# A change to a kernel

A Trainium2 kernel in raw Bass. Each change is traced through the code before it is run; then its result is given, and at the end why.

## The inputs

From the reference program:

~~~python
D_MODEL = 1024
BATCH = 1
SEQ = 512
DEPTH = 2
N_A_LAYERS = DEPTH // 2
N_B_LAYERS = DEPTH - N_A_LAYERS
D_FF = 2816
RMS_EPS = 1e-6
RWKV_HEAD_DIM = 64
RWKV_HEADS = D_MODEL // RWKV_HEAD_DIM
D_DECAY_LORA = 64
D_AAA_LORA = 64
D_MV_LORA = 32
D_GATE_LORA = 64
GN_EPS = 64e-5
DIL_GROUPS = ((128, 1), (512, 4), (2048, 16))
N_GROUPS = len(DIL_GROUPS)
ATTN_HEAD_DIM = 64
ATTN_HEADS = D_MODEL // ATTN_HEAD_DIM
Q_WIDTH = N_GROUPS * ATTN_HEADS * ATTN_HEAD_DIM
NEG_INF = -1e30
kernel_name = "rwkv7_yoco_dilated_macaron"
_drawn_inputs = setup_inputs
def setup_inputs(seed: int = 0) -> dict:
    key = jax.random.key(seed)
    ks = iter(jax.random.split(key, 40))
    f32 = jnp.float32
    D, F, NA, NB = D_MODEL, D_FF, N_A_LAYERS, N_B_LAYERS
    H, N = RWKV_HEADS, RWKV_HEAD_DIM
    def nrm(shape, scale):
        return jax.random.normal(next(ks), shape, f32) * scale
    def gain(shape):
        return 1.0 + nrm(shape, 0.02)
    def unif(shape, lo, hi):
        return jax.random.uniform(next(ks), shape, f32, lo, hi)
    return {
        "x": nrm((BATCH, SEQ, D), 1.0),
        "ffn_norm": gain((DEPTH, 2, D)),
        "ffn_w_in": nrm((DEPTH, 2, D, 2 * F), D ** -0.5),
        "ffn_w_out": nrm((DEPTH, 2, F, D), F ** -0.5),
        "mix_norm": gain((DEPTH, D)),
        "rwkv_mu": unif((NA, 6, D), 0.0, 1.0),
        "rwkv_w_rkv": nrm((NA, 3, D, D), D ** -0.5),
        "rwkv_w0": unif((NA, D), -5.0, -1.0),
        "rwkv_w1": nrm((NA, D, D_DECAY_LORA), D ** -0.5),
        "rwkv_w2": nrm((NA, D_DECAY_LORA, D), 0.1 * D_DECAY_LORA ** -0.5),
        "rwkv_a0": nrm((NA, D), 0.1),
        "rwkv_a1": nrm((NA, D, D_AAA_LORA), D ** -0.5),
        "rwkv_a2": nrm((NA, D_AAA_LORA, D), 0.5 * D_AAA_LORA ** -0.5),
        "rwkv_v0": 1.0 + nrm((NA - 1, D), 0.1),
        "rwkv_v1": nrm((NA - 1, D, D_MV_LORA), D ** -0.5),
        "rwkv_v2": nrm((NA - 1, D_MV_LORA, D), 0.5 * D_MV_LORA ** -0.5),
        "rwkv_g1": nrm((NA, D, D_GATE_LORA), D ** -0.5),
        "rwkv_g2": nrm((NA, D_GATE_LORA, D), D_GATE_LORA ** -0.5),
        "rwkv_k_k": 0.85 + nrm((NA, D), 0.05),
        "rwkv_k_a": 1.0 + nrm((NA, D), 0.05),
        "rwkv_r_k": nrm((NA, H, N), 0.1),
        "rwkv_ln_w": gain((NA, D)),
        "rwkv_ln_b": nrm((NA, D), 0.02),
        "rwkv_w_o": nrm((NA, D, D), D ** -0.5),
        "kv_norm": gain((D,)),
        "w_kv": nrm((D, 2 * Q_WIDTH), D ** -0.5),
        "k_norm": gain((N_GROUPS, ATTN_HEAD_DIM)),
        "attn_w_q": nrm((NB, D, Q_WIDTH), D ** -0.5),
        "q_norm": gain((NB, N_GROUPS, ATTN_HEAD_DIM)),
        "attn_w_o": nrm((NB, ATTN_HEADS * ATTN_HEAD_DIM, D), (ATTN_HEADS * ATTN_HEAD_DIM) ** -0.5),
    }
def setup_inputs(seed=0):
    import zlib
    import numpy as np
    out = dict(_drawn_inputs(seed))
    spreads = {}
    factors = {'ffn_norm': 3.323,
     'mix_norm': 2.884,
     'rwkv_w1': 8.0,
     'rwkv_w2': 8.0,
     'rwkv_k_k': 3.06,
     'rwkv_ln_w': 5.329,
     'rwkv_ln_b': 5.223,
     'kv_norm': 8.0,
     'k_norm': 8.0,
     'q_norm': 8.0}
    for name, (base, spread) in spreads.items():
        noise = np.random.default_rng([zlib.crc32(name.encode()), seed]).standard_normal(out[name].shape)
        drawn = base * np.exp(spread * noise) if base else spread * noise
        out[name] = __import__('jax').numpy.asarray(drawn.astype(out[name].dtype))
    for name, factor in factors.items():
        out[name] = (out[name] * factor).astype(out[name].dtype)
    return out
~~~

## The kernel

This version passes the check below. Parts that the changes do not touch are left out, as marked.

~~~python
from contextlib import ExitStack
import numpy as np
import concourse.bass as bass
from concourse import mybir
F32 = mybir.dt.float32
F32R = mybir.dt.float32r
ALU = mybir.AluOpType
ACT = mybir.ActivationFunctionType
AX = mybir.AxisListType
BF16 = mybir.dt.bfloat16
NEG = -1e30
P = 128
SLOTS = 4
LEAD = SLOTS - 1
# ... lines 15 to 25 stand in the diff
    _, T, D = x_in.shape
    KT = D // P
    FF = a["ffn_w_out"].shape[2]
    FT = FF // P
    TB = T // P
# ... lines 31 to 36 left out
    with ctx:
# ... lines 38 to 42 left out
        bank = [ctx.enter_context(nc.psum_tensor(f"bank{i}", [P, 512], F32)) for i in range(8)]
        def tensors(stack, **shapes):
            return [stack.enter_context(nc.sbuf_tensor(n, [P, *sh], dt)) for n, (sh, dt) in shapes.items()]
        CH, HD = 64, 64
        NC, UNITS = T // CH, 2 * TB
        x, w_hi, ident, ones, par, stat = tensors(
            ctx, x=((KT, T), F32), w_hi=((SLOTS, CHUNK), F32R), ident=((P,), F32), ones=((P,), F32),
            par=((232,), F32), stat=((4, 16), F32))
        with ExitStack() as c:
            am, inv_x, inv_g = tensors(c, am=((2, UNITS, 4 * P), F32), inv_x=((2, 4, P), F32), inv_g=((2, 4, P), F32))
# ... lines 53 to 55 left out
        with ExitStack() as c:
            xg_hi, xg_lo, hid_hi, hid_lo, gate, up = tensors(
                c, xg_hi=((KT, T), F32R), xg_lo=((KT, T), F32R), hid_hi=((FT, T), F32R), hid_lo=((FT, T), F32R),
                gate=((2, T), F32), up=((2, T), F32))
        with ExitStack() as c:
            x_rows, par_rows = tensors(c, x_rows=((TB, D), F32), par_rows=((2, P), F32))
        with ExitStack() as c:
            with ExitStack() as c1:
                h, mixed, mix_hi, mix_lo, lora1 = tensors(
                    c1, h=((KT, T + 1), F32), mixed=((4, T), F32), mix_hi=((4, T), F32R), mix_lo=((4, T), F32R),
# ... lines 66 to 78 stand in the diff
            k_all, r_all, v_all, lora_u, lora2 = tensors(
                c, k_all=((KT, T), F32), r_all=((KT, T), F32), v_all=((TB, D), F32), lora_u=((3, T), F32),
                lora2=((2, D), F32))
        NG = a["k_norm"].shape[0]
        HEADS = D // HD
        with ExitStack() as c:
# ... lines 85 to 91 left out
            _, q_all = tensors(c, xg_again=((2 * KT, T), F32), q_all=((KT, NG, T), F32))
# ... lines 93 to 122 left out
        for i, (name, _) in enumerate(vectors):
            PAR[name] = i * KT
        ROWS_A = P // KT
        def col(name, k):
            return par[:, PAR[name] + k:PAR[name] + k + 1]
        PAR_QK = len(vectors) * KT
# ... lines 129 to 144 left out
        work_done = sem("work_done")
        work_read = [sem(f"work_read{i}") for i in range(2)]
        EVENTS = dict(
            undecay=1, decay=1, kkr=1, sq=1, scan_p=NC, scan_r=NC, floor=1, inv=1, spread_pre=1, tk=1, kp=1, kka=1, bt=1,
            kt=1, ar=4, pend=1, rk=1, firstm=2, first=2, t=10, x=10, g=10, gs=10, u=10, us=10, z=NC, zs=NC, sa=NC, sas=NC,
            st=NC - 1, decayed=NC - 2, state=NC - 1, y=NC, ys=1, ysq=1, ginv=1, groot=1, spread_post=1, yl=1, biased=1,
            y_hi=1, y_lo=1)
# ... lines 152 to 159 left out
        w_landed = [[sem(f"w_landed{i}_{h}") for h in range(2)] for i in range(SLOTS)]
# ... lines 161 to 187 left out
        keys_landed = [[sem(f"keys_landed{i}_{g}") for g in range(3)] for i in range(2)]
        values_landed = [[sem(f"values_landed{i}_{g}") for g in range(3)] for i in range(2)]
# ... lines 190 to 202 left out
        def load_chunk(sp, c, halves, i=None, step=0):
            s = c % SLOTS
            if i is not None or c >= SLOTS:
                sp.wait_ge(w_lo_ready, plus(c - SLOTS + 1, i, step))
# ... lines 207 to 214 left out
        def split_hi(act, c, i=None, step=0):
            s = c % SLOTS
            for h in range(2):
                act.wait_ge(w_landed[s][h], plus((c // SLOTS + 1) * 16, i, step * 16 // SLOTS))
            if i is not None or c >= SLOTS:
                act.wait_ge(w_used, plus(c - SLOTS + 1, i, step))
            act.activation(w_hi[:, s, :], w_raw[:, s, :], ACT.Copy).then_inc(w_hi_ready, 1)
        def split_lo(pool, c, i=None, step=0):
            s = c % SLOTS
            pool.wait_ge(w_hi_ready, plus(c + 1, i, step))
            pool.tensor_tensor(w_lo[:, s, :], w_raw[:, s, :], w_hi[:, s, :].bitcast(F32),
                               ALU.subtract).then_inc(w_lo_ready, 1)
# ... lines 227 to 252 left out
        def update_dve(dve, ph):
# ... lines 254 to 263 left out
                dve.scalar_tensor_tensor(x[:, m], bank[m][:, :], ph["scale"], x[:, m],
                                         ALU.mult, ALU.add).then_inc(x_new, 1)
            def low(m):
                dve.wait_ge(xg_hi_ready, KT * p + m + 1)
                dve.scalar_tensor_tensor(xg_lo[:, m], x[:, m], col(ph["gain"], m), xg_hi[:, m].bitcast(F32),
                                         ALU.mult, ALU.subtract).then_inc(xg_lo_ready, 1)
# ... lines 270 to 288 left out
        def update_act(act, ph):
# ... lines 290 to 292 left out
            for m in range(KT):
                act.wait_ge(x_new, KT * u + m + 1)
                if p is not None:
                    act.activation(xg_hi[:, m], x[:, m], ACT.Copy, scale=col(ph["gain"], m)).then_inc(xg_hi_ready, 1)
                if st is not None:
                    if KT * st + m >= 2:
                        act.wait_ge(ssq_ready, KT * st + m - 1)
                    act.activation(square[:, m % 2], x[:, m], ACT.Square).then_inc(sq_ready, 1)
# ... lines 301 to 353 left out
        def ffn_act(act, ph):
            n, c0 = ph["n"], ph["c0"]
            base = ph["nth"] * FT
            def silus(t, i=None):
                for f in range(2):
                    act.wait_ge(gate_scaled, plus(base + t + f + 1, i, 4))
                    act.activation(gate[:, f], gate[:, f], ACT.Silu).then_inc(silu_done, 1)
                for f in range(2):
                    act.wait_ge(hid_done, plus(base + t + f + 1, i, 4))
                    act.activation(hid_hi[:, bass.ds(plus(t + f, i, 4), 1), :], up[:, f:f + 1, :],
                                   ACT.Copy).then_inc(hid_hi_ready, 1)
# ... lines 365 to 381 left out
        def ffn_dve(dve, ph):
            n, c0 = ph["n"], ph["c0"]
            base = ph["nth"] * FT
            def evacuate(t, half, i=None):
# ... lines 386 to 394 left out
                for f in range(2):
                    dve.wait_ge(silu_done, plus(base + t + f + 1, i, 4))
                    dve.wait_ge(up_scaled, plus(base + t + f + 1, i, 4))
                    dve.tensor_tensor(up[:, f], gate[:, f], up[:, f], ALU.mult).then_inc(hid_done, 1)
                for f in range(2):
                    dve.wait_ge(hid_hi_ready, plus(base + t + f + 1, i, 4))
                    tile = bass.ds(plus(t + f, i, 4), 1)
                    dve.tensor_tensor(hid_lo[:, tile, :], up[:, f:f + 1, :], hid_hi[:, tile, :].bitcast(F32),
                                      ALU.subtract).then_inc(hid_lo_ready, 1)
# ... lines 404 to 414 left out
        def ffn_pe(pe, ph):
# ... lines 416 to 450 left out
            def rows(c, k, order, start=False, stop=False, i=None):
# ... lines 452 to 468 left out
        def start_load(sp):
# ... lines 470 to 472 left out
            for i, v in enumerate((a["k_norm"], a["q_norm"][0])):
                row = PAR_QK - P + i * NG
                for half in range(2):
                    sp.dma_start(par_rows[row:row + NG, 1, half * HD:(half + 1) * HD], v).then_inc(par_landed, 16)
            for b in range(TB):
                sp.dma_start(x_rows[:, b, :], x_in[0, b * P:(b + 1) * P, :]).then_inc(x_landed[b], 16)
        def start_pool(pool):
            pool.memset(ident[:, :], 0.0).then_inc(id_zero, 1)
# ... lines 481 to 484 left out
        def start_pe(pe):
# ... lines 486 to 495 left out
            pe.transpose(bank[0][:, 0:P], par_rows[:, 0, :], ident[:, :]).then_inc(par_turned, 1)
            pe.transpose(bank[1][:, 0:rows_b], par_rows[0:rows_b, 1, :], ident[0:rows_b, 0:rows_b]).then_inc(par_turned, 1)
        def start_act(act):
            rows_b = PAR_EXT - P
            act.wait_ge(par_turned, 2)
            act.activation(par[:, 0:P], bank[0][:, 0:P], ACT.Copy).then_inc(par_ready, 1)
            act.activation(par[:, P:P + rows_b], bank[1][:, 0:rows_b], ACT.Copy).then_inc(par_ready, 1)
# ... lines 503 to 505 left out
        HD = 64
        PAIRS_H = D // P
        CH = 64
        NC = T // CH
        UNITS = 2 * TB
# ... lines 511 to 515 left out
        LEVELS = [1, 2, 4, 8, 16, 32]
# ... lines 517 to 523 left out
        def mix_act(act, n, c0):
# ... lines 525 to 530 left out
            act.activation(mixed[:, s], h[:, k, 0:T], ACT.Copy, scale=col(f"mu{j}", k)).then_inc(shift_scaled, 1)
# ... lines 532 to 536 left out
        def mix_hi_act(act, n, c0):
# ... lines 538 to 541 left out
            act.activation(mix_hi[:, s], mixed[:, s], ACT.Copy).then_inc(mix_hi_ready, 1)
        def mix_lo_dve(dve, n):
            s, t = n % RING, n - LORA_TILES
            dve.wait_ge(mix_hi_ready, t + 1)
            dve.tensor_tensor(mix_lo[:, s], mixed[:, s], mix_hi[:, s].bitcast(F32),
                              ALU.subtract).then_inc(mix_lo_ready, 1)
        def rwkv_load(sp, ph):
# ... lines 549 to 555 left out
            sp.dma_start(lora2[0:HD, 0], a["rwkv_w2"][0]).then_inc(lora_landed, 16)
            sp.dma_start(lora2[HD:P, 0], a["rwkv_a2"][0]).then_inc(lora_landed, 16)
            sp.dma_start(lora2[0:HD, 1], a["rwkv_g2"][0]).then_inc(lora_landed, 16)
# ... lines 559 to 581 left out
        def lora_act(act, j):
            act.wait_ge(mix_used, KT * (j + 1))
            act.wait_ge(lora_zero, 2)
            if j == 0:
                act.activation(lora_u[0:HD, 0], bank[0][0:HD, :], ACT.Tanh).then_inc(lora_ready, 1)
            elif j == 1:
                act.activation(lora_u[HD:P, 1], bank[1][HD:P, :], ACT.Copy).then_inc(lora_ready, 1)
            else:
                act.activation(lora_u[0:HD, 2], bank[2][0:HD, :], ACT.Sigmoid).then_inc(lora_ready, 1)
        def copy_projection(act, i, c0):
            for m in range(8):
# ... lines 593 to 600 left out
                act.activation(dst, bank[m][:, :], ACT.Copy).then_inc(projection_copied, 1)
        def rwkv_project_dve(dve, ph):
# ... lines 603 to 608 left out
            dve.memset(lora_u[:, :, :], 0.0).then_inc(lora_zero, 1)
            dve.memset(lora2[:, 1], 0.0).then_inc(lora_zero, 1)
# ... lines 611 to 620 left out
        def rwkv_project_pe(pe, ph):
# ... lines 622 to 633 left out
            for i in range(3):
                for k in range(KT):
# ... lines 636 to 639 left out
                    for m in range(8):
# ... lines 641 to 649 left out
                            last = products_turned(pe, bank[m][:, :], s, m % 2 * 512,
                                                   mix_hi[:, ms, m // 2 * P:m // 2 * P + P],
                                                   mix_lo[:, ms, m // 2 * P:m // 2 * P + P], k == 0, k == KT - 1)
                        if k == KT - 1 and m < 7:
# ... lines 654 to 670 stand in the diff
        def work_free(pe, q, w):
            n = work_at[q, w]
            if n >= 2:
                pe.wait_ge(work_read[n % 2], n // 2)
        def work_full(eng, q, w):
            if q >= 0:
                eng.wait_ge(work_done, work_at[q, w] + 1)
        def read_work(ins, q, w):
            ins.then_inc(work_read[work_at[q, w] % 2], 1)
        def after_read(eng, q, w):
            if q >= 0:
                n = work_at[q, w]
                eng.wait_ge(work_read[n % 2], n // 2 + 1)
        def need(eng, name, q, n=None):
            per = EVENTS[name]
            if q >= 0 and per * q + (per if n is None else n) > 0:
                eng.wait_ge(S[name], per * q + (per if n is None else n))
        def done(ins, name):
# ... lines 689 to 712 stand in the diff
                                    ident[:, :])
            last.then_inc(work_done, 1)
# ... lines 715 to 728 stand in the diff
            work_full(act, q, "za")
# ... lines 730 to 764 stand in the diff
            done(dve.tensor_scalar(kkr[:, :], k_all[:, q], col("rwkv_k_k", q), None, ALU.mult), "kkr")
            need(dve, "pend", q - 1)
            need(dve, "decay", q)
            for c in range(NC):
                done(dve.tensor_tensor_scan(pcum[:, c, 1:CH + 1], dec[:, c * CH:(c + 1) * CH], ones[:, 0:CH],
                                            1.0, ALU.mult, ALU.mult), "scan_p")
# ... lines 771 to 776 stand in the diff
            need(dve, "floor", q)
# ... lines 778 to 784 stand in the diff
            read_work(dve.tensor_tensor(kkr[:, :], kkr[:, :], work_bank(q, "inorm")[:, :], ALU.mult), q, "inorm")
            after_read(dve, q, "za")
            after_read(dve, q, "inorm")
# ... lines 788 to 792 left out
            for hh in range(2):
                done(dve.scalar_tensor_tensor(chunks(ar[:, q % 2, hh, 0]), pcum[:, :, 0:CH], head_mask[:, 2 + hh:3 + hh],
                                              chunks(kkr[:, :]), ALU.mult, ALU.mult), "ar")
                done(dve.scalar_tensor_tensor(chunks(ar[:, q % 2, hh, 1]), pcum[:, :, 1:CH + 1], head_mask[:, hh:hh + 1],
                                              chunks(r_all[:, q]), ALU.mult, ALU.mult), "ar")
# ... lines 798 to 803 stand in the diff
            work_full(dve, q, "bonus")
            after_read(dve, q, "turn_v")
            if q >= 2:
                need(dve, "biased", q - 2)
            read_work(dve.tensor_tensor(bonus_v[:, q % 2], work_bank(q, "bonus")[:, :], vt[:, :], ALU.mult), q, "bonus")
        def pre_pool(pool, q, _):
# ... lines 810 to 813 left out
            need(pool, "scan_r", q)
            need(pool, "kka", q)
            done(pool.tensor_tensor(bt[:, :], bt[:, :], kt[:, :], ALU.mult), "bt")
# ... lines 817 to 825 stand in the diff
                o = work_bank(q, f"unit{u}")
# ... lines 827 to 855 stand in the diff
                done(dve.tensor_tensor(inv_u[:, q % 2, us, :], am[:, q % 2, us, 0:P],
                                       level_mask[:, 0:1, :].to_broadcast([P, BATCH, P]), ALU.mult), "firstm")
# ... lines 858 to 898 stand in the diff
                need(pe, "us", q)
                after_read(pe, q, "turn_k")
                after_read(pe, q, "turn_b")
            if c > 0:
                need(pe, "state", q, c)
            for hh in range(2):
                u, dst = hh * TB + b, bank[4][rows, hh * HD:(hh + 1) * HD]
                if c > 0:
                    pe.matmul(dst, ar[:, q % 2, hh, 0, b * P + o:b * P + o + CH], state[:, c % 2, :], start=True, stop=False)
# ... lines 908 to 918 stand in the diff
                              v_all[rows, b, q * P + hh * HD:q * P + (hh + 1) * HD], start=True, stop=False)
                    if hh == 0:
                        need(pe, "sas", q, c + 1)
                    last = pe.matmul(bank[6][hh * HD:(hh + 1) * HD, 0:HD],
                                     btok[rows, q % 2, b * P + hh * HD:b * P + (hh + 1) * HD],
                                     sas[rows, hh * HD:(hh + 1) * HD], start=False, stop=True)
                done(last, "st")
            else:
                need(pe, "sas", q, c + 1)
            if c == 0:
                need(pe, "ys", q - 1)
            for hh in range(2):
                u, dst = hh * TB + b, bank[7][hh * HD:(hh + 1) * HD, c * CH:(c + 1) * CH]
                if c > 0:
                    pe.matmul(dst, state[:, c % 2, :], ar[:, q % 2, hh, 1, b * P + o:b * P + o + CH], start=True, stop=False)
                pe.matmul(dst, v_all[:, b, q * P + hh * HD:q * P + (hh + 1) * HD], am[:, q % 2, u, 384 + o:384 + o + CH],
                          start=c == 0, stop=False)
# ... lines 936 to 955 stand in the diff
            nxt = state[:, (c + 1) % 2, :]
            if c == 0:
                need(dve, "y", q - 1)
                need(dve, "pend", q)
# ... lines 960 to 998 stand in the diff
            after_read(dve, q, "var")
# ... lines 1000 to 1010 stand in the diff
            need(dve, "biased", q)
            work_full(dve, q, "gate")
            ins = dve.tensor_tensor(ys[:, :], ys[:, :], work_bank(q, "gate")[:, :], ALU.mult)
            read_work(ins, q, "gate")
# ... lines 1015 to 1023 stand in the diff
            def chain(ins):
                nonlocal count
                count += 1
# ... lines 1027 to 1052 left out
                chain(pool.memset(head_mask[half * HD:(half + 1) * HD, i:i + 1], value))
            chain(pool.memset(pcum[:, :, 0:1], 1.0))
            pool.memset(zs[:, :], 0.0).then_inc(masks_ready, 1)
        def rwkv_act(act, ph):
# ... lines 1057 to 1063 stand in the diff
        def rwkv_dve(dve, ph):
            rwkv_project_dve(dve, ph)
# ... lines 1066 to 1077 stand in the diff
            rwkv_project_pe(pe, ph)
            pe.wait_ge(projection_copied, 24)
            pe.wait_ge(masks_ready, 1)
            for kind, q, n in steps:
# ... lines 1082 to 1106 left out
        def qkv_source(kind, g, hf, j):
            w, first = (a["attn_w_q"][0], 0) if kind == "q" else (a["w_kv"], 0 if kind == "k" else NG * D)
# ... lines 1109 to 1118 left out
        def store_group(sp, ph, gi):
            kind, g, hf = ph["groups"][gi]
# ... lines 1121 to 1132 left out
        def banks_free(pe, ph, gi, b):
            if gi < 2:
                return
            kind, g, hf = ph["groups"][gi - 2]
# ... lines 1137 to 1175 left out
        def qkv_act(act, ph):
            act.wait_ge(root_ready, ph["stat"] + 1)
            for gi, (kind, g, hf) in enumerate(ph["groups"]):
# ... lines 1179 to 1183 left out
                if kind == "v":
# ... lines 1185 to 1187 left out
                    for b in range(0, TB, 2):
                        act.activation(stage[:, gi % 2, b], bank[4 * (gi % 2) + b][:, :], ACT.Copy,
                                       scale=rs_col(g, b)).then_inc(v_even, 1)
                    continue
                n = NORMED[kind, g, hf]
                for b in range(TB):
                    if n > 0:
                        act.wait_ge(group_turned, TB * (n - 1) + b + 1)
                    act.activation(raw[:, b], bank[4 * (gi % 2) + b][:, :], ACT.Copy,
                                   scale=rs_col(g, b)).then_inc(group_raw, 1)
                for b in range(TB):
# ... lines 1199 to 1201 left out
                    act.activation(raw_sq[:, b % 2], raw[:, b], ACT.Square).then_inc(group_squared, 1)
                act.wait_ge(group_inv, n + 1)
                act.activation(group_stat[:, 3, :], group_stat[:, 2, :], ACT.Sqrt).then_inc(group_root, 1)
                for b in range(0, TB, 2):
# ... lines 1206 to 1208 left out
                    act.activation(*group_place(kind, g, hf, gi, b), ACT.Copy, **gain_of(kind, g)).then_inc(staged_even, 1)
# ... lines 1210 to 1261 left out
        def qkv_pool(pool, ph):
# ... lines 1263 to 1267 left out
            steps = attn_mask_steps(pool)
            pool.wait_ge(x_new, KT * (ph["x"] + 1))
            for t in range(max(n, len(steps))):
                if t < n:
                    split_lo(pool, c + t)
                if t < len(steps):
                    if t < n:
                        pool.wait_ge(w_lo_ready, c + t + 1)
                    steps[t]().then_inc(attn_mask_step, 1)
# ... lines 1277 to 1279 left out
        def attn_mask_steps(pool):
            causal, band = masks_f[:, 0], masks_f[:, 1]
            res = [lambda: pool.memset(masks_f[:, :, :], 0.0),
# ... lines 1283 to 1426 left out
        def attn_act(act, ph):
            qkv_act(act, ph)
            for i in range(NU + 2):
# ... lines 1430 to 1439 left out
                if i >= 2:
                    q, f, hh = UNITS_A[i - 2]
                    if hh == 1:
# ... lines 1443 to 1447 left out
                        act.activation(dst, src, ACT.Copy).then_inc(u_copied[f], 1)
                if 1 <= i <= NU:
# ... lines 1450 to 1452 left out
                    act.activation(probs_t[:, (i - 1) % 2, 0:4], bank[4][:, :].rearrange("p (n t) -> p n t", t=P),
                                   ACT.Copy).then_inc(turn_read[0], 1)
# ... lines 1455 to 1457 left out
            for q in range(PAIRS_H):
                act.wait_ge(weighted, 3 * (q + 1))
                act.activation(o_hl[:, q, 0], q_all[:, q, 0], ACT.Copy).then_inc(o_hi_ready, 1)
# ... lines 1461 to 1463 left out
        def attn_dve(dve, ph):
# ... lines 1465 to 1503 left out
            dve.tensor_tensor(joint[:, 1], joint[:, 0], neg0, ALU.subtract).then_inc(merged, 1)
            dve.tensor_tensor(joint[:, 2], joint[:, 0], neg1, ALU.subtract).then_inc(merged, 1)
# ... lines 1506 to 1522 left out
            for q in range(PAIRS_H):
# ... lines 1524 to 1532 left out
                dve.tensor_tensor(o_hl[:, q, 1], q_all[:, q, 0], o_hl[:, q, 0].bitcast(F32),
                                  ALU.subtract).then_inc(o_lo_ready, 1)
# ... lines 1535 to 1595 left out
        def _(sp):
# ... lines 1597 to 1601 left out
        def _(pool):
# ... lines 1603 to 1608 left out
        def _(act):
# ... lines 1610 to 1617 left out
        def _(dve):
# ... lines 1619 to 1625 left out
        def _(pe):
# ... lines 1627 to 1644 left out
~~~

## The check

Each version is built for the chip and then run in the instruction-level simulator with its race detector on. The run must end, and the outputs must be finite and agree with the reference within bounds. A version can fail by a data race, a semaphore race, a deadlock, NaN or inf, wrong values, a read of memory that it has not written, or a refusal by the build. The simulator fills memory that was never written with NaN and refuses most reads of bytes that still belong to an earlier tile. The race detector takes semaphore waits and drains, with what follows from them, as order. Queue order serves between TensorE's matmuls and transposes, except in the row-tile case below; on another engine it does not order a compute instruction's write after an earlier compute instruction's read, whatever the distance. It also counts as data races, when nothing orders them, two engines on one PSUM bank and 32-partition quadrant, reads included; two matmuls from different row tiles of one tiling mode into one bank and quadrant; and two Pool instructions in which different Q7 cores both read or both write the same 16 partitions, the cores being counted from each operand's start partition. A wait on an engine's compute instruction covers its earlier compute instructions. Most reads of SBUF or PSUM bytes last written under another tensor's name are refused, padding included.

## Change 1, to the kernel above

~~~diff
--- before.py
+++ after.py
@@ -15,11 +15,28 @@
 CHUNK = 1024
 KV_PHASE = 3
 MIXER_SMALL = 16960
+def front_steps(q, levels):
+    res = [("zwza", q, 0), ("norm", q, 0), ("inorm", q, 0), ("bonus", q, 0), ("turn_bk", q, 0)]
+    res += [("units", q, u) for u in range(4)] + [("turn", q, 0)]
+    for l in range(1, levels):
+        res += [("lift", q, l), ("join", q, l)] + ([("flip", q, l)] if l < levels - 1 else [])
+    return res
+def back_steps(q, chunks):
+    res = []
+    for c in range(chunks):
+        res += [("z", q, c), ("sa", q, c), ("y", q, c)]
+    return res + [("mean", q, 0), ("var", q, 0), ("ivar", q, 0), ("gate", q, 0)]
 def rwkv_steps(pairs, levels, chunks):
-    steps = []
+    steps = front_steps(0, levels)
     for q in range(pairs):
-        steps += [("pre", q, 0), ("units", q, 0)] + [("level", q, l) for l in range(1, levels)]
-        steps += [("scan", q, c) for c in range(chunks)] + [("post", q, 0)]
+        back = back_steps(q, chunks)
+        front = front_steps(q + 1, levels) if q + 1 < pairs else []
+        given = 0
+        for i, step in enumerate(back):
+            steps.append(step)
+            upto = (i + 1) * len(front) // len(back)
+            steps += front[given:upto]
+            given = upto
     return steps
 def build(nc, a, out, lo=0, upto=99):
     x_in = a["x"]
@@ -66,13 +83,14 @@
                     lora1=((3, KT, HD), F32))
             with ExitStack() as c2:
                 (inv_u, ar, btok, ktok, pcum, dec, bt, kt, kkr, sqt, rk, vt, bonus_v, ys, spread_t, unit_mask, level_mask,
-                 head_ones, head_mean, head_mask, cst, pend, state, decayed, zs, sas) = tensors(
+                 head_ones, head_mean, head_mask, cst, pend, state, decayed, zs, sas, ysqt, spread_y) = tensors(
                     c2, inv_u=((2, UNITS, P), F32), ar=((2, 2, 2, T), F32), btok=((2, T), F32), ktok=((2, T), F32),
                     pcum=((NC, CH + 1), F32), dec=((T,), F32), bt=((T,), F32), kt=((T,), F32), kkr=((T,), F32),
                     sqt=((T,), F32), rk=((T,), F32), vt=((T,), F32), bonus_v=((2, T), F32), ys=((T,), F32),
                     spread_t=((8, HD), F32), unit_mask=((4 * P,), F32), level_mask=((6, P), F32), head_ones=((P,), F32),
                     head_mean=((P,), F32), head_mask=((4,), F32), cst=((6, 8), F32), pend=((2, NC), F32),
-                    state=((2, HD), F32), decayed=((HD,), F32), zs=((2 * HD,), F32), sas=((2 * HD,), F32))
+                    state=((2, HD), F32), decayed=((HD,), F32), zs=((2 * HD,), F32), sas=((2 * HD,), F32),
+                    ysqt=((T,), F32), spread_y=((8, HD), F32))
             tensors(c, both=((MIXER_SMALL,), F32))
             with ExitStack() as c3:
                 y_hi, y_lo = tensors(c3, y_hi=((KT, T), F32R), y_lo=((KT, T), F32R))
@@ -654,17 +672,13 @@
                             last.then_inc(projected, 1)
                     last.then_inc(w_used, 1)
         BATCH = 4
-        WORK_PRE = ["zw", "za", "norm", "inorm", "turn_b", "turn_k", "turn_v", "bonus"]
-        WORK_POST = ["mean", "var", "ivar", "gate"]
         steps = rwkv_steps(PAIRS_H, len(LEVELS), NC)
+        WORK = dict(zwza=["zw", "za"], norm=["norm"], inorm=["inorm"], bonus=["turn_v", "bonus"],
+                    turn_bk=["turn_b", "turn_k"], mean=["mean"], var=["var"], ivar=["ivar"], gate=["gate"])
         work_order = []
-        for kind, q, _ in steps:
-            if kind == "pre":
-                work_order += [(q, w) for w in WORK_PRE]
-            if kind == "units":
-                work_order += [(q, f"unit{u}") for u in range(UNITS)]
-            if kind == "post":
-                work_order += [(q, w) for w in WORK_POST]
+        for kind, q, n in steps:
+            names = [f"unit{2 * n}", f"unit{2 * n + 1}"] if kind == "units" else WORK.get(kind, [])
+            work_order += [(q, w) for w in names]
         work_at = {w: i for i, w in enumerate(work_order)}
         def work_bank(q, w):
             return bank[work_at[q, w] % 2]
@@ -689,24 +703,22 @@
             ins.then_inc(S[name], 1)
         def chunks(t):
             return t.rearrange("p (c t) -> p c t", t=CH)
-        def pre_pe(pe, q, _):
+        def zwza_pe(pe, q, _):
             for w, j in (("zw", 0), ("za", 1)):
                 work_free(pe, q, w)
                 pe.matmul(work_bank(q, w)[:, :], lora2[:, 0, q * P:(q + 1) * P], lora_u[:, j],
                           start=True, stop=True).then_inc(work_done, 1)
+        def norm_pe(pe, q, _):
             work_free(pe, q, "norm")
             need(pe, "sq", q)
             for b in range(TB):
                 last = pe.matmul(work_bank(q, "norm")[:, 2 * b:2 * b + 2], sqt[:, b * P:(b + 1) * P], head_mask[:, 0:2],
                                  start=True, stop=True)
             last.then_inc(work_done, 1)
-            spread_heads_pe(pe, q, "inorm", 1)
-            for w, t, e in (("turn_b", bt, "bt"), ("turn_k", kt, "kt")):
-                work_free(pe, q, w)
-                need(pe, e, q)
-                for b in range(TB):
-                    last = pe.transpose(work_bank(q, w)[:, b * P:(b + 1) * P], t[:, b * P:(b + 1) * P], ident[:, :])
-                last.then_inc(work_done, 1)
+        def inorm_pe(pe, q, _):
+            need(pe, "spread_pre", q)
+            spread_heads_pe(pe, q, "inorm", spread_t)
+        def bonus_pe(pe, q, _):
             work_free(pe, q, "turn_v")
             for b in range(TB):
                 last = pe.transpose(work_bank(q, "turn_v")[:, b * P:(b + 1) * P], v_all[:, b, q * P:(q + 1) * P],
@@ -715,14 +727,20 @@
             work_free(pe, q, "bonus")
             need(pe, "rk", q)
             pe.matmul(work_bank(q, "bonus")[:, :], head_ones[:, :], rk[:, :], start=True, stop=True).then_inc(work_done, 1)
-        def spread_heads_pe(pe, q, w, n):
+        def turn_bk_pe(pe, q, _):
+            for w, t, e in (("turn_b", bt, "bt"), ("turn_k", kt, "kt")):
+                work_free(pe, q, w)
+                need(pe, e, q)
+                for b in range(TB):
+                    last = pe.transpose(work_bank(q, w)[:, b * P:(b + 1) * P], t[:, b * P:(b + 1) * P], ident[:, :])
+                last.then_inc(work_done, 1)
+        def spread_heads_pe(pe, q, w, source):
             work_free(pe, q, w)
-            need(pe, ("spread_pre", "spread_post")[n - 1], q)
             for b in range(TB):
-                last = pe.matmul(work_bank(q, w)[:, b * P:(b + 1) * P], spread_t[:, 2 * b:2 * b + 2, :], ident[:, :],
+                last = pe.matmul(work_bank(q, w)[:, b * P:(b + 1) * P], source[:, 2 * b:2 * b + 2, :], ident[:, :],
                                  start=True, stop=True)
             last.then_inc(work_done, 1)
-        def pre_act(act, q, _):
+        def zwza_act(act, q, _):
             work_full(act, q, "zw")
             need(act, "scan_p", q - 1)
             read_work(act.activation(dec[:, :], work_bank(q, "zw")[:, :], ACT.Sigmoid, bias=col("rwkv_w0", q)), q, "zw")
@@ -730,35 +748,30 @@
             work_full(act, q - 1, f"unit{UNITS - 1}")
             read_work(act.activation(bt[:, :], work_bank(q, "za")[:, :], ACT.Sigmoid, bias=col("rwkv_a0", q)), q, "za")
             need(act, "kkr", q)
-            last_sq_use(act, q)
+            work_full(act, q - 1, "norm")
             done(act.activation(sqt[:, :], kkr[:, :], ACT.Square), "sq")
             after_read(act, q, "zw")
             done(act.activation(kt[:, :], dec[:, :], ACT.Exp, scale=DECAY), "undecay")
             need(act, "undecay", q)
             done(act.activation(dec[:, :], dec[:, :], ACT.Exp, scale=-DECAY), "decay")
+        def norm_act(act, q, _):
             work_full(act, q, "norm")
             need(act, "floor", q - 1)
             read_work(act.activation(cst[:, 0, :], work_bank(q, "norm")[:, 0:8], ACT.Sqrt), q, "norm")
+        def bonus_act(act, q, _):
+            after_read(act, q - 1, "bonus")
+            read_work_copy(act, q, "turn_v", vt[:, :])
+        def turn_bk_act(act, q, _):
             if q >= 2:
                 need(act, "st", q - 2)
             read_work_copy(act, q, "turn_b", btok[:, q % 2])
             read_work_copy(act, q, "turn_k", ktok[:, q % 2])
-            after_read(act, q - 1, "bonus")
-            read_work_copy(act, q, "turn_v", vt[:, :])
         def read_work_copy(act, q, w, dst):
             work_full(act, q, w)
             read_work(act.activation(dst, work_bank(q, w)[:, :], ACT.Copy), q, w)
-        def last_sq_use(act, q):
-            before = [w for w in work_order[:work_at[q, "norm"]] if w[1] in ("var", "norm")]
-            if before:
-                work_full(act, *before[-1])
-        def spread_source_dve(dve, q, row, n):
-            before = [w for w in work_order[:work_at[q, "inorm" if n == 1 else "ivar"]] if w[1] in ("inorm", "ivar")]
-            if before:
-                work_full(dve, *before[-1])
-            done(dve.tensor_copy(spread_t[:, :, :], cst[:, row, :].unsqueeze(2).to_broadcast([P, 8, HD])),
-                 ("spread_pre", "spread_post")[n - 1])
-        def pre_dve(dve, q, _):
+        def spread_source_dve(dve, source, row, name):
+            done(dve.tensor_copy(source[:, :, :], cst[:, row, :].unsqueeze(2).to_broadcast([P, 8, HD])), name)
+        def zwza_dve(dve, q, _):
             need(dve, "sq", q - 1)
             need(dve, "ar", q - 1)
             need(dve, "kka", q - 1)
@@ -771,6 +784,7 @@
             for c in range(NC):
                 done(dve.tensor_tensor_scan(kt[:, c * CH:(c + 1) * CH], kt[:, c * CH:(c + 1) * CH], ones[:, 0:CH],
                                             1.0, ALU.mult, ALU.mult), "scan_r")
+        def norm_dve(dve, q, _):
             after_read(dve, q, "norm")
             need(dve, "inv", q - 1)
             done(dve.tensor_scalar(cst[:, 1, :], cst[:, 0, :], 1e-12, None, ALU.max), "floor")
@@ -778,7 +792,9 @@
             need(dve, "spread_pre", q - 1)
             done(dve.reciprocal(cst[:, 2, :], cst[:, 1, :]), "inv")
             need(dve, "inv", q)
-            spread_source_dve(dve, q, 2, 1)
+            work_full(dve, q - 1, "inorm")
+            spread_source_dve(dve, spread_t, 2, "spread_pre")
+        def inorm_dve(dve, q, _):
             work_full(dve, q, "inorm")
             need(dve, "kkr", q)
             need(dve, "sq", q)
@@ -798,6 +814,7 @@
             if q >= 2:
                 need(dve, "state", q - 2)
             done(dve.tensor_copy(pend[:, q % 2, :], pcum[:, :, CH]), "pend")
+        def bonus_dve(dve, q, _):
             need(dve, "kp", q)
             done(dve.scalar_tensor_tensor(rk[:, :], r_all[:, q], col("rwkv_r_k", q), k_all[:, q],
                                           ALU.mult, ALU.mult), "rk")
@@ -817,9 +834,9 @@
             need(pool, "kp", q)
             need(pool, "bt", q)
             done(pool.tensor_tensor(kt[:, :], k_all[:, q], kt[:, :], ALU.mult), "kt")
-        def units_pe(pe, q, _):
+        def units_pe(pe, q, n):
             need(pe, "ar", q)
-            for u in range(UNITS):
+            for u in (2 * n, 2 * n + 1):
                 hh, b = u // TB, u % TB
                 blk = slice(b * P, (b + 1) * P)
                 work_free(pe, q, f"unit{u}")
@@ -827,29 +844,16 @@
                 rhs = ar[:, q % 2, hh, :, blk]
                 pe.matmul(o[:, 0:256], bt[:, blk], rhs, start=True, stop=True)
                 pe.matmul(o[:, 256:512], kt[:, blk], rhs, start=True, stop=True).then_inc(work_done, 1)
-            for v in range(2):
-                need(pe, "first", q, v + 1)
-                need(pe, "us", q - 1)
-                for u in range(BATCH):
-                    last = pe.transpose(bank[2 + v][:, u * P:(u + 1) * P], inv_u[:, q % 2, v * BATCH + u, :], ident[:, :])
-                done(last, "t")
-        def units_act(act, q, _):
-            for v in range(2):
-                turn_x_act(act, q, v, 0)
-        def turn_x_act(act, q, v, l):
-            need(act, "t", q, 2 * l + v + 1)
-            if l == 0:
-                need(act, "g", q - 1)
-            done(act.activation(inv_x[:, v], bank[2 + v][:, :].rearrange("p (u t) -> p u t", t=P), ACT.Copy), "x")
-        def units_dve(dve, q, _):
-            for u in range(UNITS):
+        def units_dve(dve, q, n):
+            for u in (2 * n, 2 * n + 1):
                 work_full(dve, q, f"unit{u}")
                 if u == 0:
                     need(dve, "y", q - 2)
                     need(dve, "us", q - 1)
                 read_work(dve.tensor_tensor(am[:, q % 2, u, :], work_bank(q, f"unit{u}")[:, :], unit_mask[:, :],
                                             ALU.mult), q, f"unit{u}")
-            for v in range(2):
+            if n % 2 == 1:
+                v = n // 2
                 us = slice(v * BATCH, (v + 1) * BATCH)
                 after_read(dve, q, f"unit{v * BATCH + BATCH - 1}")
                 after_read(dve, q, f"unit{v * BATCH + BATCH - 2}")
@@ -858,41 +862,52 @@
                 need(dve, "firstm", q, v + 1)
                 done(dve.tensor_tensor(inv_u[:, q % 2, us, :], inv_u[:, q % 2, us, :],
                                        ident[:, :].unsqueeze(1).to_broadcast([P, BATCH, P]), ALU.add), "first")
-        def level_pe(pe, q, l):
+        def turn_pe_units(pe, q, _):
+            for v in range(2):
+                need(pe, "first", q, v + 1)
+                need(pe, "us", q - 1)
+                for u in range(BATCH):
+                    last = pe.transpose(bank[2 + v][:, u * P:(u + 1) * P], inv_u[:, q % 2, v * BATCH + u, :], ident[:, :])
+                done(last, "t")
+        def turn_act_units(act, q, l):
+            for v in range(2):
+                need(act, "t", q, 2 * l + v + 1)
+                if l == 0:
+                    need(act, "g", q - 1)
+                done(act.activation(inv_x[:, v], bank[2 + v][:, :].rearrange("p (u t) -> p u t", t=P), ACT.Copy), "x")
+        def lift_pe(pe, q, l):
             for v in range(2):
                 need(pe, "x", q, 2 * (l - 1) + v + 1)
                 for u in range(BATCH):
                     last = pe.matmul(bank[2 + v][:, u * P:(u + 1) * P], am[:, q % 2, v * BATCH + u, 0:P],
                                      inv_x[:, v, u, :], start=True, stop=True)
                 done(last, "g")
+        def lift_dve(dve, q, l):
+            for v in range(2):
+                need(dve, "g", q, 2 * (l - 1) + v + 1)
+                done(dve.tensor_tensor(inv_g[:, v], bank[2 + v][:, :].rearrange("p (u t) -> p u t", t=P),
+                                       level_mask[:, l:l + 1, :].to_broadcast([P, BATCH, P]), ALU.mult), "gs")
+        def join_pe(pe, q, l):
             for v in range(2):
                 need(pe, "gs", q, 2 * (l - 1) + v + 1)
                 for u in range(BATCH):
                     last = pe.matmul(bank[2 + v][:, u * P:(u + 1) * P], inv_g[:, v, u, :],
                                      inv_u[:, q % 2, v * BATCH + u, :], start=True, stop=True)
                 done(last, "u")
-            if l < len(LEVELS) - 1:
-                for v in range(2):
-                    need(pe, "us", q, 2 * (l - 1) + v + 1)
-                    for u in range(BATCH):
-                        last = pe.transpose(bank[2 + v][:, u * P:(u + 1) * P], inv_u[:, q % 2, v * BATCH + u, :],
-                                            ident[:, :])
-                    done(last, "t")
-        def level_act(act, q, l):
-            if l < len(LEVELS) - 1:
-                for v in range(2):
-                    turn_x_act(act, q, v, l)
-        def level_dve(dve, q, l):
-            for v in range(2):
-                need(dve, "g", q, 2 * (l - 1) + v + 1)
-                done(dve.tensor_tensor(inv_g[:, v], bank[2 + v][:, :].rearrange("p (u t) -> p u t", t=P),
-                                       level_mask[:, l:l + 1, :].to_broadcast([P, BATCH, P]), ALU.mult), "gs")
+        def join_dve(dve, q, l):
             for v in range(2):
                 us = slice(v * BATCH, (v + 1) * BATCH)
                 need(dve, "u", q, 2 * (l - 1) + v + 1)
                 done(dve.tensor_tensor(inv_u[:, q % 2, us, :], inv_u[:, q % 2, us, :],
                                        bank[2 + v][:, :].rearrange("p (u t) -> p u t", t=P), ALU.add), "us")
-        def scan_pe(pe, q, c):
+        def flip_pe(pe, q, l):
+            for v in range(2):
+                need(pe, "us", q, 2 * (l - 1) + v + 1)
+                for u in range(BATCH):
+                    last = pe.transpose(bank[2 + v][:, u * P:(u + 1) * P], inv_u[:, q % 2, v * BATCH + u, :],
+                                        ident[:, :])
+                done(last, "t")
+        def z_pe(pe, q, c):
             b, o = c // 2, c % 2 * CH
             rows = slice(o, o + CH)
             if c == 0:
@@ -908,11 +923,31 @@
                 last = pe.matmul(dst, am[:, q % 2, u, 256 + o:256 + o + CH],
                                  v_all[:, b, q * P + hh * HD:q * P + (hh + 1) * HD], start=c == 0, stop=True)
             done(last, "z")
+        def z_act(act, q, c):
+            rows = slice(c % 2 * CH, c % 2 * CH + CH)
+            need(act, "z", q, c + 1)
+            done(act.activation(zs[rows, :], bank[4][rows, 0:2 * HD], ACT.Copy), "zs")
+        def z_dve(dve, q, c):
+            if 0 < c < NC - 1:
+                need(dve, "state", q, c)
+                done(dve.tensor_scalar(decayed[:, :], state[:, c % 2, :], pend[:, q % 2, c:c + 1], None, ALU.mult),
+                     "decayed")
+        def sa_pe(pe, q, c):
+            b, o = c // 2, c % 2 * CH
+            rows = slice(o, o + CH)
             need(pe, "zs", q, c + 1)
             for hh in range(2):
                 last = pe.matmul(bank[5][rows, hh * HD:(hh + 1) * HD], inv_u[:, q % 2, hh * TB + b, rows],
                                  zs[:, hh * HD:(hh + 1) * HD], start=True, stop=True)
             done(last, "sa")
+        def sa_act(act, q, c):
+            rows = slice(c % 2 * CH, c % 2 * CH + CH)
+            need(act, "sa", q, c + 1)
+            need(act, "y", q, c - 1)
+            done(act.activation(sas[rows, :], bank[5][rows, 0:2 * HD], ACT.Copy), "sas")
+        def y_pe(pe, q, c):
+            b, o = c // 2, c % 2 * CH
+            rows = slice(o, o + CH)
             if c < NC - 1:
                 for hh in range(2):
                     pe.matmul(bank[6][hh * HD:(hh + 1) * HD, 0:HD], ktok[rows, q % 2, b * P + hh * HD:b * P + (hh + 1) * HD],
@@ -936,20 +971,11 @@
                 last = pe.matmul(dst, sas[rows, hh * HD:(hh + 1) * HD], am[rows, q % 2, u, 128 + o:128 + o + CH],
                                  start=False, stop=True)
             done(last, "y")
-        def scan_act(act, q, c):
-            rows = slice(c % 2 * CH, c % 2 * CH + CH)
-            need(act, "z", q, c + 1)
-            done(act.activation(zs[rows, :], bank[4][rows, 0:2 * HD], ACT.Copy), "zs")
-            need(act, "sa", q, c + 1)
-            need(act, "y", q, c - 1)
-            done(act.activation(sas[rows, :], bank[5][rows, 0:2 * HD], ACT.Copy), "sas")
-        def scan_dve(dve, q, c):
+        def y_dve(dve, q, c):
             if c == NC - 1:
                 return
             p_end = pend[:, q % 2, c:c + 1]
             if c > 0:
-                need(dve, "state", q, c)
-                done(dve.tensor_scalar(decayed[:, :], state[:, c % 2, :], p_end, None, ALU.mult), "decayed")
                 need(dve, "decayed", q, c)
             need(dve, "st", q, c + 1)
             need(dve, "y", q, c)
@@ -960,39 +986,32 @@
                 done(dve.tensor_scalar(nxt, bank[6][:, 0:HD], p_end, None, ALU.mult), "state")
             else:
                 done(dve.scalar_tensor_tensor(nxt, bank[6][:, 0:HD], p_end, decayed[:, :], ALU.mult, ALU.add), "state")
-        def post_pe(pe, q, _):
+        def mean_pe(pe, q, _):
             work_free(pe, q, "mean")
             need(pe, "ys", q)
             pe.matmul(work_bank(q, "mean")[:, :], head_mean[:, :], ys[:, :], start=True, stop=True).then_inc(work_done, 1)
+        def mean_act(act, q, _):
+            need(act, "y", q)
+            need(act, "y_lo", q - 1)
+            done(act.activation(ys[:, :], bank[7][:, :], ACT.Copy), "ys")
+        def mean_dve(dve, q, _):
+            work_full(dve, q, "mean")
+            read_work(dve.tensor_tensor(ys[:, :], ys[:, :], work_bank(q, "mean")[:, :], ALU.subtract), q, "mean")
+        def var_pe(pe, q, _):
             work_free(pe, q, "var")
             need(pe, "ysq", q)
             for b in range(TB):
-                last = pe.matmul(work_bank(q, "var")[:, 2 * b:2 * b + 2], sqt[:, b * P:(b + 1) * P], head_mask[:, 0:2],
+                last = pe.matmul(work_bank(q, "var")[:, 2 * b:2 * b + 2], ysqt[:, b * P:(b + 1) * P], head_mask[:, 0:2],
                                  start=True, stop=True)
             last.then_inc(work_done, 1)
-            spread_heads_pe(pe, q, "ivar", 2)
-            work_free(pe, q, "gate")
-            pe.matmul(work_bank(q, "gate")[:, :], lora2[:, 1, q * P:(q + 1) * P], lora_u[:, 2],
-                      start=True, stop=True).then_inc(work_done, 1)
-        def post_act(act, q, _):
-            need(act, "y", q)
-            need(act, "y_lo", q - 1)
-            done(act.activation(ys[:, :], bank[7][:, :], ACT.Copy), "ys")
+        def var_act(act, q, _):
             after_read(act, q, "mean")
-            before = [w for w in work_order[:work_at[q, "var"]] if w[1] in ("var", "norm")]
-            work_full(act, *before[-1])
-            done(act.activation(sqt[:, :], ys[:, :], ACT.Square), "ysq")
+            work_full(act, q - 1, "var")
+            done(act.activation(ysqt[:, :], ys[:, :], ACT.Square), "ysq")
             need(act, "ginv", q)
             need(act, "spread_post", q - 1)
             done(act.activation(cst[:, 5, :], cst[:, 4, :], ACT.Sqrt), "groot")
-            after_read(act, q, "ivar")
-            done(act.activation(ys[:, :], ys[:, :], ACT.Identity, bias=col("rwkv_ln_b", q), scale=col("rwkv_ln_w", q)), "yl")
-            after_read(act, q, "gate")
-            need(act, "rk", q)
-            done(act.activation(y_hi[:, q], ys[:, :], ACT.Copy), "y_hi")
-        def post_dve(dve, q, _):
-            work_full(dve, q, "mean")
-            read_work(dve.tensor_tensor(ys[:, :], ys[:, :], work_bank(q, "mean")[:, :], ALU.subtract), q, "mean")
+        def var_dve(dve, q, _):
             work_full(dve, q, "var")
             need(dve, "ginv", q - 1)
             read_work(dve.tensor_scalar(cst[:, 3, :], work_bank(q, "var")[:, 0:8], 1.0 / HD, GN_EPS, ALU.mult, ALU.add), q, "var")
@@ -1000,11 +1019,28 @@
             need(dve, "groot", q - 1)
             done(dve.reciprocal(cst[:, 4, :], cst[:, 3, :]), "ginv")
             need(dve, "groot", q)
-            spread_source_dve(dve, q, 5, 2)
+            work_full(dve, q - 1, "ivar")
+            spread_source_dve(dve, spread_y, 5, "spread_post")
+        def ivar_pe(pe, q, _):
+            need(pe, "spread_post", q)
+            spread_heads_pe(pe, q, "ivar", spread_y)
+        def ivar_act(act, q, _):
+            after_read(act, q, "ivar")
+            done(act.activation(ys[:, :], ys[:, :], ACT.Identity, bias=col("rwkv_ln_b", q), scale=col("rwkv_ln_w", q)), "yl")
+        def ivar_dve(dve, q, _):
             work_full(dve, q, "ivar")
             after_read(dve, q, "mean")
             need(dve, "ysq", q)
             read_work(dve.tensor_tensor(ys[:, :], ys[:, :], work_bank(q, "ivar")[:, :], ALU.mult), q, "ivar")
+        def gate_pe(pe, q, _):
+            work_free(pe, q, "gate")
+            pe.matmul(work_bank(q, "gate")[:, :], lora2[:, 1, q * P:(q + 1) * P], lora_u[:, 2],
+                      start=True, stop=True).then_inc(work_done, 1)
+        def gate_act(act, q, _):
+            after_read(act, q, "gate")
+            need(act, "rk", q)
+            done(act.activation(y_hi[:, q], ys[:, :], ACT.Copy), "y_hi")
+        def gate_dve(dve, q, _):
             need(dve, "yl", q)
             after_read(dve, q, "bonus")
             done(dve.tensor_tensor(ys[:, :], ys[:, :], bonus_v[:, q % 2], ALU.add), "biased")
@@ -1015,9 +1051,15 @@
             after_read(dve, q, "gate")
             need(dve, "y_hi", q)
             done(dve.tensor_tensor(y_lo[:, q], ys[:, :], y_hi[:, q].bitcast(F32), ALU.subtract), "y_lo")
-        STEP_PE = dict(pre=pre_pe, units=units_pe, level=level_pe, scan=scan_pe, post=post_pe)
-        STEP_ACT = dict(pre=pre_act, units=units_act, level=level_act, scan=scan_act, post=post_act)
-        STEP_DVE = dict(pre=pre_dve, units=units_dve, level=level_dve, scan=scan_dve, post=post_dve)
+        def no_step(engine, q, n):
+            pass
+        STEP_PE = dict(zwza=zwza_pe, norm=norm_pe, inorm=inorm_pe, bonus=bonus_pe, turn_bk=turn_bk_pe, units=units_pe,
+                       turn=turn_pe_units, lift=lift_pe, join=join_pe, flip=flip_pe, z=z_pe, sa=sa_pe, y=y_pe,
+                       mean=mean_pe, var=var_pe, ivar=ivar_pe, gate=gate_pe)
+        STEP_ACT = dict(zwza=zwza_act, norm=norm_act, bonus=bonus_act, turn_bk=turn_bk_act, turn=turn_act_units,
+                        flip=turn_act_units, z=z_act, sa=sa_act, mean=mean_act, var=var_act, ivar=ivar_act, gate=gate_act)
+        STEP_DVE = dict(zwza=zwza_dve, norm=norm_dve, inorm=inorm_dve, bonus=bonus_dve, units=units_dve, lift=lift_dve,
+                        join=join_dve, z=z_dve, y=y_dve, mean=mean_dve, var=var_dve, ivar=ivar_dve, gate=gate_dve)
         def pool_masks(pool):
             pool.wait_ge(projection_copied, 24)
             count = 0
@@ -1057,7 +1099,7 @@
             rwkv_project_act(act, ph)
             act.wait_ge(masks_ready, 1)
             for kind, q, n in steps:
-                STEP_ACT[kind](act, q, n)
+                STEP_ACT.get(kind, no_step)(act, q, n)
             for t in range(LEAD):
                 split_hi(act, ph["c0"] + 3 * KT + t)
             split_hi_run(act, ph["c0"] + 3 * KT + LEAD, min(KT, CHUNKS - ph["c0"] - 3 * KT - LEAD))
@@ -1066,12 +1108,12 @@
             dve.wait_ge(projection_copied, 24)
             dve.wait_ge(masks_ready, 1)
             for kind, q, n in steps:
-                STEP_DVE[kind](dve, q, n)
+                STEP_DVE.get(kind, no_step)(dve, q, n)
         def rwkv_pool(pool, ph):
             split_lo_run(pool, ph["c0"] + LEAD, 3 * KT - LEAD)
             pool_masks(pool)
             for kind, q, n in steps:
-                if kind == "pre":
+                if kind == "zwza":
                     pre_pool(pool, q, n)
             split_lo_run(pool, ph["c0"] + 3 * KT, min(KT + LEAD, CHUNKS - ph["c0"] - 3 * KT))
         def rwkv_pe(pe, ph):
~~~

### Trace

1. Hunks in order.
- `rwkv_steps`: the sequential list becomes a merge; front(q+1) is spread through back(q).
- Allocation: c2 gains `ysqt` (T) and `spread_y` (8, HD). `MIXER_SMALL = 16960` stays as a context line.
- `WORK`/`work_order`: order over banks 0 and 1; `turn_v` and `bonus` now precede `turn_b` and `turn_k`.
- `pre_*` is split into zwza, norm, inorm, bonus, turn_bk; `last_sq_use` is replaced by waits on `q - 1`.
- `units_*` is cut into four pairs plus turn; `level_*` into lift, join, flip (banks 2, 3, `inv_x`, `inv_g`).
- `scan_*` is cut into z, sa, y (banks 4 to 7); `decayed` moves to `z_dve`.
- `post_*` is cut into mean, var, ivar, gate, using `ysqt` and `spread_y`.
- Dispatch: `.get(kind, no_step)`; the Pool keys on "zwza".

2. Step list. front has 5+4+1 steps, then levels 1..5 give 2 each plus flip for 1..4, so 24. back has 8·3+4 = 28. For i=0 `upto` = 24//28 = 0; i=1 gives 1; i=27 gives 24. Everything in front(q+1) is issued by the end of back(q), and back(q+1) starts after it.

3. Does the work-bank order match PE's order? PE issues zw, za, norm, inorm, turn_v, bonus, turn_b, turn_k, units 2n and 2n+1, and for back mean, var, ivar, gate. `work_order` is built from the same steps in the same order. `work_free` waits `work_read[n % 2] >= n // 2`, so item n is written only after item n-2 was read, and the increments on one semaphore are chained through PE. Bank parity may change per q; `work_at` follows it.

4. Deadlock inside the front? `bonus_pe` needs "rk" from `bonus_dve`, which needs "kp" from the Pool. The Pool depends on `inorm_dve`, an earlier step (the left-out lines of 788 and 810 hold part of that chain). `turn_k` needs bonus to have been read; `bonus_dve` needs turn_v read by `bonus_act`, an earlier step on both engines. norm: ACT reads, DVE floors and spreads, `inorm_pe` waits "spread_pre". No backward edge appears.

5. Deadlock in the back? var: `var_act` writes ysqt after mean was read; PE; DVE "ginv"; ACT "groot"; DVE "spread_post". gate: DVE needs "yl" from `ivar_act`, then reads; ACT writes y_hi; DVE writes y_lo. Each arrow points forward.

6. Event counts. "t": 2 + 4·2 = 10. "x": the same. "g", "gs", "u", "us": 5·2 = 10. "decayed": `0 < c < NC - 1` gives 6 = NC-2. `flip` passes l, so `2 * l + v + 1` is 3 and 4 at l=1, the third and fourth turns. All agree with EVENTS.

7. Is double buffering enough under the overlap? am and inv_u of q+1 use the other parity from q; `units_dve` waits "y" of q-2. pend waits "state" of q-2; btok and ktok wait "st" of q-2. For ar the wait may sit in left-out lines, but DVE has already passed mean(q-2), whose ys copy waited all "y" of q-2, so the order exists regardless. sqt is front-only: `work_full(act, q - 1, "norm")` covers its last reader. bt and kt wait for `unit7` of q-1. Banks 2 and 3 belong to the front, 4 to 7 to the back, so the overlap adds no shared PSUM bank.

8. decayed, c=1: `need(dve, "state", q, c)` covers the write of state[1] and the earlier reader of decayed; `y_dve` waits "decayed" q,c before using it. For c=6 the count is 6. The move is sound.

9. Allocation. The nesting says that c1 and c2 each start at one base and are freed, then `tensors(c, both=((MIXER_SMALL,), F32))` reserves 16960 words from that base. Behind it c3 puts `y_hi, y_lo`, frees them, and `k_all, r_all, ...` take the same place. Thus y_hi[:, q] overlays k_all[:, q] by design, which matches `need(act, "rk", q)` in `gate_act`. The question is whether c2 still fits under 16960 words.

10. Words per partition, T=512. inv_u 2048, ar 4096 (6144), btok and ktok 2048 (8192), pcum 520 (8712), dec, bt, kt, kkr, sqt, rk, vt 7·512 (12296), bonus_v 1024 (13320), ys 512 (13832), spread_t 512 (14344), unit_mask 512 (14856), level_mask 768 (15624), head_ones and head_mean 256 (15880), head_mask 4 (15884), cst 48 (15932), pend 16 (15948), state 128 (16076), decayed 64 (16140), zs and sas 256 (16396). The old sum is 16396 < 16960. Now ysqt takes 16396..16908 and spread_y 16908..17420. That is 69680 bytes against 67840. Padding can only raise it. spread_y passes the end of `both` by at least 460 words, into k_all[:, 0, 0:460] and equally y_hi[:, 0, 0:460].

11. What happens there? At q=0 `spread_source_dve(dve, spread_y, 5, "spread_post")` overwrites the start of k_all[:, 0], whose readers belong to front(0) and are finished. PE reads spread_y in ivar(0), under its own name. `gate_act` then writes y_hi[:, 0] after `ivar` was read: ordered. `gate_dve` reads y_hi[:, 0] for y_lo: still intact.

12. At q=1 DVE writes spread_y again, now over words of y_hi[:, 0] that are still live. Is this a race? DVE's y_lo(0) read is followed by "y_lo", which `mean_act(1)` awaits with `need(act, "y_lo", q - 1)`; its ys leads to mean and back to DVE. So the order exists, and the overwrite is clean for the race detector. It repeats up to q=7, so y_hi[:, 0] is never restored.

13. Consumer. y_hi and y_lo are the split operand built for the output projection by rwkv_w_o; its PE lines are left out, but channel tile 0 is part of that contraction. When y_hi[:, 0] is read there, at least 460 of its 512 words were last written under the name spread_y. The check refuses most reads of bytes last written under another tensor's name. Had it been let through, values would be wrong.

14. Remaining places. Could the build refuse? The reservation after c2 is unchanged and c2 alone is smaller than `both` plus the tensors behind it, so space does not run out. The new operands, fp32 SBUF tiles on ACT, DVE and PE, are of the kinds spread_t and sqt already had. `ysqt` ends at 16908 and stays inside. `col` and `cst` rows 0 to 2 against 3 to 5 stay disjoint between front and back.

15. Weighing. The schedule itself traces clean for order and counts. The allocation does not: two new tensors overrun the fixed reservation by at least 1840 bytes, and from pair 1 on spread_y destroys part of y_hi[:, 0]. This holds on every schedule; the accesses are ordered, so a refused read of another tensor's bytes in the output projection is expected ahead of wrong values.

Verdict before the run: it reads memory that it has not written, or goes out of bounds (chance of passing: 5 in 100).

### Result

The version read memory that it had not written, or went out of bounds.

~~~text
RuntimeError: Attempt to read data for sbuf tensor y_hi (id: 63) accessed memory that's potentially conflicting with
  - spread_y (line 62, 
~~~

## Trying a fix

Steps 10 to 13 found it: the message's `y_hi` read meets bytes of `spread_y`, at least 460 words past 16960; ids and the cut tail add nothing. `ysqt` alone fits, and its life ends before the spread's begins, so both can share it without growing `MIXER_SMALL`.

~~~diff
--- before.py
+++ after.py
@@ -84,5 +84,5 @@
             with ExitStack() as c2:
                 (inv_u, ar, btok, ktok, pcum, dec, bt, kt, kkr, sqt, rk, vt, bonus_v, ys, spread_t, unit_mask, level_mask,
-                 head_ones, head_mean, head_mask, cst, pend, state, decayed, zs, sas, ysqt, spread_y) = tensors(
+                 head_ones, head_mean, head_mask, cst, pend, state, decayed, zs, sas, ysqt) = tensors(
                     c2, inv_u=((2, UNITS, P), F32), ar=((2, 2, 2, T), F32), btok=((2, T), F32), ktok=((2, T), F32),
                     pcum=((NC, CH + 1), F32), dec=((T,), F32), bt=((T,), F32), kt=((T,), F32), kkr=((T,), F32),
@@ -91,5 +91,5 @@
                     head_mean=((P,), F32), head_mask=((4,), F32), cst=((6, 8), F32), pend=((2, NC), F32),
                     state=((2, HD), F32), decayed=((HD,), F32), zs=((2 * HD,), F32), sas=((2 * HD,), F32),
-                    ysqt=((T,), F32), spread_y=((8, HD), F32))
+                    ysqt=((T,), F32))
             tensors(c, both=((MIXER_SMALL,), F32))
             with ExitStack() as c3:
@@ -1007,5 +1007,5 @@
         def var_act(act, q, _):
             after_read(act, q, "mean")
-            work_full(act, q - 1, "var")
+            work_full(act, q - 1, "ivar")
             done(act.activation(ysqt[:, :], ys[:, :], ACT.Square), "ysq")
             need(act, "ginv", q)
@@ -1021,8 +1021,8 @@
             need(dve, "groot", q)
             work_full(dve, q - 1, "ivar")
-            spread_source_dve(dve, spread_y, 5, "spread_post")
+            spread_source_dve(dve, chunks(ysqt[:, :]), 5, "spread_post")
         def ivar_pe(pe, q, _):
             need(pe, "spread_post", q)
-            spread_heads_pe(pe, q, "ivar", spread_y)
+            spread_heads_pe(pe, q, "ivar", chunks(ysqt[:, :]))
         def ivar_act(act, q, _):
             after_read(act, q, "ivar")
~~~

The allocation sums to 16908 words, under 16960 unless padding exceeds 52 words. DVE overwrites `ysqt` only after `work_full` on "var"; ACT overwrites it for the next pair only after "ivar" of the previous one. No event count changes. Remaining risks are allocator padding, the sliced view as a stationary operand, and a schedule fault that the refused read hid. These look small beside the closed overrun. Chance of passing: 84 in 100.

The patched version passed the check.

The pass confirms that sharing `ysqt` keeps the tensors within `both`; the patched version was not run on a chip. It cures the fault, giving up only the spread's own buffer. The wait on "ivar" adds no new order: `after_read(act, q, "mean")` already puts the square behind the previous pair's `ivar` on PE. That hunk was not tested alone, and no other printed place needs mending.

## Why change 1 failed

The rule comes from the check's text: most reads of bytes last written under another tensor's name are refused. Before the change, c2's 16396 words ended inside `both` with about 560 words to spare, so no tensor of c2 reached `y_hi`. A chip would be harmed: at least 460 of the 512 words per partition of `y_hi`'s tile 0 would really hold spread statistics, as the code shows. That was not run on a chip.

The trace in hindsight. The forecast was right. Steps 9, 10 and 12 decided it: the sum recounts exactly, and ordered writes still ruin `y_hi[:, 0]`. The step counts (24 and 28), the event counts and the six `decayed` increments recount too. Steps 4, 7 and 13 leaned on left-out lines: the Pool's waits, the wait for `ar` and the projection's reads. The other order claims of steps 3 to 8 rest on the printed waits and gain support from the patched version's pass, which keeps that schedule and shares one buffer in the back.

To carry over. When a change adds tensors to a scope whose space is later reserved by a hand-set constant, sum the scope's words against that constant and see which tensor follows it and how long that tensor stays live.
